# A change to a kernel

A Trainium2 kernel in raw Bass. Each change is traced through the code before it is run; then its result is given, and at the end why.

## The inputs

From the reference program:

~~~python
D_MODEL = 2048
BATCH = 1
SEQ = 256
DEPTH = 2
CHUNK = 64
N_MIXERS = 2
Q_BLOCK = 128
MLA_HEADS = 16
QK_NOPE = 128
QK_ROPE = 64
V_HEAD = 128
Q_LORA = 512
KV_LORA = 512
ROPE_THETA = 10000.0
MLA_QK = QK_NOPE + QK_ROPE
MLA_WIDTH = MLA_HEADS * V_HEAD
MLA_IN = Q_LORA + KV_LORA + QK_ROPE + MLA_WIDTH
ML_HEADS = 8
ML_QK = 128
ML_V = 256
ML_QK_WIDTH = ML_HEADS * ML_QK
ML_WIDTH = ML_HEADS * ML_V
CONV_W = 4
ML_IN = 2 * ML_QK_WIDTH + 2 * ML_WIDTH + 2 * ML_HEADS + ML_WIDTH
ALPHA = (2 * DEPTH) ** 0.25
BETA = (8 * DEPTH) ** -0.25
EPS = 1e-6
DEPTH_2 = 1
HEAD_DIM = 128
N_HEADS_A = D_MODEL // 256
N_KV_A = max(1, N_HEADS_A // 4)
N_HEADS_B = D_MODEL // 256
GRID_W = 64
NA_ROWS = 8
NA_COLS = 16
ROPE_AXIS_DIM = HEAD_DIM // 2
D_FF = -(-(8 * D_MODEL) // (3 * 256)) * 256
NORM_EPS = 1e-6
D_IN = sum(IN_SPLITS)
_drawn_inputs = setup_inputs
def setup_inputs(seed=0):
    out = dict(first_inputs(seed))
    for name, value in second_inputs(seed + 1).items():
        if name != "x":
            out[name + "_2"] = value
    return out
def setup_inputs(seed=0):
    import zlib
    import numpy as np
    out = dict(_drawn_inputs(seed))
    spreads = {}
    factors = {'mla_q_norm': 8.0,
     'mla_kv_norm': 8.0,
     'ml_conv_b': 8.0,
     'ml_head_norm': 8.0,
     'b_ada_2': 3.21,
     'norm1_w_2': 8.0,
     'q_norm_w_2': 8.0,
     'k_norm_w_2': 8.0,
     'nat_rpb_2': 8.0,
     'norm2_w_2': 3.644}
    for name, (base, spread) in spreads.items():
        noise = np.random.default_rng([zlib.crc32(name.encode()), seed]).standard_normal(out[name].shape)
        drawn = base * np.exp(spread * noise) if base else spread * noise
        out[name] = __import__('jax').numpy.asarray(drawn.astype(out[name].dtype))
    for name, factor in factors.items():
        out[name] = (out[name] * factor).astype(out[name].dtype)
    return out
~~~

## The kernel

This version passes the check below. Parts that the changes do not touch are left out, as marked.

~~~python
from contextlib import ExitStack
import concourse.bass as bass
from concourse import mybir
import numpy as np
ALU = mybir.AluOpType
ACT = mybir.ActivationFunctionType
AX_X = mybir.AxisListType.X
F32 = mybir.dt.float32
F32R = mybir.dt.float32r
I32 = mybir.dt.int32
P = 128
SEQ = 256
# ... lines 13 to 16 left out
HALF = 512
# ... lines 18 to 27 left out
GRID_W, NA_COLS, REL_R, REL_C = 64, 16, 6, 31
# ... lines 29 to 62 left out
TURN_PLAN = (
    "c:dve kr@0:act krt@0:act krT@0:act z1@1:act cT@0:split8 qr@1:act qn0@0:act qn1@1:act qrT@0:dve kn0@1:dve "
    "kn1@0:act v0@1:act v1@0:act z0@1:act mo0@1:dve mo1@0:dve "
    "ada1a@1:act x1Ta@1:split5 mlq@0:taps8 x1Tb:split4 mlk@1:taps8 mv0:act gates:dve mv1@1:act mo_0:act mo_1:act mz0:act mz1@0:act "
    "yTa:split8 lo0:dve yTb:split8 lo1@1:dve "
    "biasa:act biasb:act ada1:dve hTa@1:split5 qa:act hTb:split4 kva@1:act qb:act kb:act g1@1:act qaT@1:act kaT@1:act vb@0:act "
# ... lines 69 to 87 left out
LAST_BLOCK = {"c": B_Z, "z1": B_QR, "qr": B_QN, "qn0": B_QN + 4, "qn1": B_KN, "kn0": B_KN + 4, "kn1": B_V,
# ... lines 89 to 98 left out
BANKS_BEFORE = {_name: 4 * _n for _n, _name in enumerate(
    ("cT", "x1Ta", "x1Tb", "yTa", "yTb", "hTa", "hTb", "mTa", "mTb", "h2Ta", "h2Tb"))}
# ... lines 101 to 104 left out
ADA_BESIDE = {"z1": 16, "kv": 12, "z0": 16, "mo0": 16, "mo1": 14, "mlq": 0, "mlk": 4, "mv0": 16, "mv1": 20, "mo_0": 18,
# ... lines 106 to 135 left out
def two_block_kernel(nc, positions, x, xT, pack, const, gate_b, qk_norm, rpbT, mla_w_in, mla_w_qb, mla_w_kvb,
# ... lines 137 to 140 left out
    with ExitStack() as ctx:
# ... lines 142 to 213 left out
        ones = at("ones", 204.5, [P, P])
# ... lines 215 to 260 left out
        ps = ctx.enter_context(nc.psum_tensor("ps", [P, 8 * HALF], F32))
        w_landed = [sem(f"w_landed{i}") for i in range(RING)]
        hi_ready, lo_ready = sem("hi_ready"), sem("lo_ready")
        block_done = sem("block_done")
# ... lines 265 to 303 left out
        def grp(name):
            return GROUP[name] * 4 * HALF
        def T(name, tok, w=COLS):
            g = grp(name) + tok * 2 * HALF
# ... lines 308 to 451 left out
        def _(pool):
# ... lines 453 to 507 left out
            pool.wait_ge(tile_split, SPLIT_BASE["hTa"] + 5)
# ... lines 509 to 517 left out
        def _(act):
# ... lines 519 to 545 left out
            def turn(name):
                act.wait_ge(*complete(name))
                return grp(name)
# ... lines 549 to 565 left out
            def operand_part(names, part, event, gain, shift):
                name = names[part]
                g = grp(name)
# ... lines 569 to 610 left out
            def key_rope_before(b):
                if b == 9:
                    act.wait_ge(*complete("kr"))
                    nc.scalar.copy(krf[:, :], ps[0:ROPE, grp("kr"):grp("kr") + SEQ]).then_inc(freed_sem["act"], 1)
# ... lines 615 to 623 left out
            each_tok("z1", lambda t: z_tok[:, t, COLS:], ACT.Silu)
            g = grp("cT")
# ... lines 626 to 691 left out
            whole("ada1a", mods[:, 0, :], width=16)
# ... lines 693 to 700 left out
            def conv_before(q):
                g = grp(("mlq", "mlk")[q])
# ... lines 703 to 758 left out
            for name, k0, b0, b1 in (("yTa", 0, 3, 8), ("yTb", 8, 8, 16)):
                for k in range(8):
                    if k % 2 == 0:
                        bank_turned(name, k // 2)
                    o = grp(name) + k * SEQ
# ... lines 764 to 791 left out
            operand_part(("hTa", "hTb"), 0, "h_full", *modulated)
            rest_blocks(B_QA, 4, 8)
            operand_part(("hTa", "hTb"), 1, "h_full", *modulated)
# ... lines 795 to 864 left out
            for name in ("mTa", "mTb"):
                g = grp(name)
# ... lines 867 to 891 left out
            def ffn_hi(p):
                act.wait_ge(ev("ffn_turned"), p + 1)
                g = grp(f"ffn{p}")
# ... lines 895 to 928 left out
        def _(dve):
# ... lines 930 to 977 left out
            def turn(name):
                dve.wait_ge(*complete(name))
                return grp(name)
# ... lines 981 to 983 left out
            def rsqrt(n, scale, src, event=None, at=0):
                a, y, t = ra[:, at:at + n], ry[:, at:at + n], rt[:, at:at + n]
                if n == 1:
# ... lines 987 to 990 left out
                    for _i in range(3):
# ... lines 992 to 994 left out
                        if event is not None and _i == 2:
# ... lines 996 to 1004 left out
                for _i in range(3):
# ... lines 1006 to 1008 left out
                    if event is not None and _i == 2:
# ... lines 1010 to 1065 left out
            nc.vector.memset(ones[:, :], 1.0).then_inc(ev("ones"), 1)
# ... lines 1067 to 1122 left out
            rest(B_Z, 16, "z1", [skip] * 9 + [rope_k])
            first3(B_QR)
            g = grp("cT")
# ... lines 1126 to 1171 left out
            def mla_gated(h):
                after(inverse[h])
                dve.wait_ge(A1["summed"], h + 1)
                if h == 0:
                    dve.wait_ge(freed_sem["act"], FREED["z1"][1])
# ... lines 1177 to 1220 left out
            def quarter(name, tok, c, event):
                dve.wait_ge(*event)
                for cc in c:
                    xs = X[:, tok, COLS + cc * HALF:COLS + (cc + 1) * HALF]
                    o = grp(name) + (2 * tok + cc) * HALF
# ... lines 1226 to 1268 left out
            def conv_before(q):
                g = grp(("mlq", "mlk")[q])
# ... lines 1271 to 1392 left out
            def split_y(name, k0):
                for k in range(8):
                    dve.wait_ge(M2["hi"], k0 + (k | 1) + 1)
                    o = grp(name) + k * SEQ
# ... lines 1397 to 1582 left out
            for name in ("mTa", "mTb"):
                g = grp(name)
# ... lines 1585 to 1623 left out
            def ffn_product(p):
                up = gate_up(grp(f"ffn{p}"))[:, :, 1, :]
# ... lines 1626 to 1628 left out
            def ffn_lo(p):
                g = grp(f"ffn{p}")
# ... lines 1631 to 1665 left out
            def last_quarter(c):
                dve.wait_ge(*(complete("down1") if c else (ev("down1_three"), 1)))
                cols_ = slice(COLS + c * HALF, COLS + (c + 1) * HALF)
                o = grp("down1") + (2 + c) * HALF
# ... lines 1670 to 1682 left out
        def _(pe):
            mm = nc.tensor.matmul
            def start(name):
# ... lines 1686 to 1688 left out
                return grp(name)
            def done(ins):
                ins.then_inc(turn_done, 1)
            def token_part(g, n_rows, H, L, b, tok, per_block=1, sub=0, cs=None, row=None):
                k = b * per_block + sub
                xh, xl = (m[:, k if row is None else row, tok * P:(tok + 1) * P] for m in (H, L))
                for x, w, first in ((xh, hi, k == 0), (xh, lo, False), (xl, hi, False)):
                    for c in cs or range(COLS // per_block // HALF):
                        o = g + (2 * tok + c) * HALF
                        c0 = (sub + c) * HALF
                        ins = mm(ps[:, o:o + HALF], x, w[:, b % RING, c0:c0 + HALF], start=first,
                                 stop=(k == n_rows - 1 and x is xl), skip_group_check=True)
                return ins
            def token_major(name, n0, nb, H, L, need=None, width=COLS, per_block=1, blocks=None,
                            then=lambda b: None, half_done=False):
                b0, b1 = blocks or (0, nb)
                g = start(name) if b0 == 0 else grp(name)
                for b in range(b0, b1 - RING if half_done else b1):
                    pe.wait_ge(lo_ready, n0 + b + 1)
                    for sub in range(per_block):
                        if need is not None:
                            pe.wait_ge(*need(b * per_block + sub))
                        for tok in range(TOK):
                            ins = token_part(g, nb * per_block, H, L, b, tok, per_block, sub)
                    ins.then_inc(block_done, 1)
                    then(b)
                if half_done:
                    for b in range(b1 - RING, b1):
                        pe.wait_ge(lo_ready, n0 + b + 1)
                        if need is not None:
                            pe.wait_ge(*need(b))
                        ins = token_part(g, nb, H, L, b, 0)
                    ins.then_inc(ev(name + "_half"), 1)
                    if half_done == "quarters":
                        for b in range(b1 - RING, b1):
                            ins = token_part(g, nb, H, L, b, 1, cs=(0,))
                        ins.then_inc(ev(name + "_three"), 1)
                    for b in range(b1 - RING, b1):
                        token_part(g, nb, H, L, b, 1, cs=(1,) if half_done == "quarters" else None) \
                            .then_inc(block_done, 1)
            def feature_block(g, k, j, H, L, first, last):
                for m in range(8):
                    for w, x, lead in ((hi, H, True), (hi, L, False), (lo, H, False)):
                        o = g + m * SEQ
                        ins = mm(ps[:, o:o + SEQ], w[:, j, m * P:(m + 1) * P], x(k),
                                 start=first and lead and m % 2 == 0, stop=last and w is lo, skip_group_check=True)
                ins.then_inc(block_done, 1)
            def feature_major(name, n0, nb, H, L, need=None, blocks=None):
                b0, b1 = blocks or (0, RING)
                g = start(name) if b0 == 0 else grp(name)
                for b in range(b0, b1):
                    pe.wait_ge(lo_ready, n0 + b + 1)
                    if need is not None:
                        pe.wait_ge(*need(b))
                    feature_block(g, b, b % RING, lambda k: H[:, k, :], lambda k: L[:, k, :], b == 0, b == nb - 1)
                if nb > RING and blocks is None:
                    with pe.Fori(1, nb // RING) as gg:
                        for j in range(RING):
                            pe.wait_ge(lo_ready, RING * gg + (n0 + j + 1))
                            feature_block(g, RING * gg + j, j, lambda k: H[:, bass.ds(k, 1), :].rearrange(flat),
                                          lambda k: L[:, bass.ds(k, 1), :].rearrange(flat), False, True)
            def small_linear(name, n, count):
                g = start(name)
                pe.wait_ge(ev("small_lo"), count)
                for k in range(KD):
                    for w, x in ((small_hi, XH), (small_hi, XL), (small_lo, XH)):
                        ins = mm(ps[0:n, g:g + SEQ], w[:, k, 0:n], x[:, k, :],
                                 start=(k == 0 and w is small_hi and x is XH),
                                 stop=(k == KD - 1 and w is small_lo), skip_group_check=True)
                done(ins)
            def transposes(name, tiles, waits={}):
                g = start(name)
                for n, (o, src) in enumerate(tiles):
                    if n in waits:
                        pe.wait_ge(*waits[n])
                    ins = nc.tensor.transpose(ps[0:src.shape[1], g + o:g + o + P], src, ident[:, :])
                    if name in BANKS_BEFORE and n % 4 == 3:
                        ins.then_inc(tiles_turned, 1)
                if name not in BANKS_BEFORE:
                    done(ins)
            def turn_first(name, src, ready, order):
                g = grp(name)
                ends = order[3::4] if order[0][1] != order[1][1] else order[1::2] if order[0][1] == TOK - 1 else ()
                for k, tok in order:
                    if k == 0:
                        pe.wait_ge(*ready[tok])
                    o = g + k * SEQ + tok * P
                    ins = nc.tensor.transpose(ps[:, o:o + P], src[:, tok, k * P:(k + 1) * P], ident[:, :])
                    if (k, tok) in ends:
                        ins.then_inc(tiles_turned, 1)
            def chunks_ready(name):
                return lambda k: (tile_split, SPLIT_BASE[name] + (k + 1 if k < 2 else k // 2 + 2))
# ... lines 1781 to 1787 stand in the diff
                    small_linear("kr", ROPE, 1)
                if b == 7:
                    g = start("krt")
                    pe.wait_ge(ev("ident"), 16)
                    pe.wait_ge(freed_sem["act"], FREED["kr"][1])
                    for tok in range(TOK):
                        ins = nc.tensor.transpose(ps[:, g + 2 * tok * HALF:g + 2 * tok * HALF + ROPE],
                                                  krf[:, tok * P:(tok + 1) * P], ident[0:ROPE, 0:ROPE])
                    done(ins)
                if b == 13:
                    pe.wait_ge(ev("k_roped"), 1)
                    transposes("krT", [(tok * P, krr_tok[:, tok].rearrange(flat)) for tok in range(TOK)])
            token_major("z1", B_Z, 16, XH, XL, then=key_rope_after)
            transposes("cT", operand_tiles(c_tok, 0))
            token_major("qr", B_QR, 4, CH, CL, lambda k: (tile_split, k + 1))
            for q in range(2):
                feature_major(f"qn{q}", B_QN + 4 * q, 4, CH, CL)
            CHv, CLv = CH[:, 4:8, :], CL[:, 4:8, :]
            pe.wait_ge(ev("q_roped"), 2)
            transposes("qrT", [(k * SEQ + tok * P, qrr_tok[:, tok, 2 * k:2 * k + 2, :].rearrange(flat))
                               for k in range(8) for tok in range(TOK)])
            for q in range(2):
                feature_major(f"kn{q}", B_KN + 4 * q, 4, CHv, CLv, lambda k: (tile_split, k + 5))
            for q in range(2):
                token_major(f"v{q}", B_V + 4 * q, 4, CHv, CLv)
            def mla_scores(h):
                if h:
                    pe.wait_ge(A1["exped"], h)
                else:
                    pe.wait_ge(ev("krT_zero"), 2)
                    pe.wait_ge(freed_sem["act"], FREED["v1"][1])
                hd = mla_head(h)
                for blk, (o, nk) in enumerate(MLA_UNITS):
                    t = slice(blk * P, (blk + 1) * P)
                    dst = ps[:, mla_score + o:mla_score + o + nk]
                    mm(dst, qT[:, hd, t], kT[:, hd, 0:nk], start=(blk == 0), stop=False, skip_group_check=True)
                    ins = mm(dst, qrT[:, hd // 2, t], krT[:, hd % 2, 0:nk], start=False, stop=True,
                             skip_group_check=True)
                ins.then_inc(A1["scored"], 1)
            def mla_turns(h):
                pe.wait_ge(A1["exped"], h + 1)
                if h:
                    pe.wait_ge(A1["copied"], h)
                for n in range(3):
                    ins = nc.tensor.transpose(ps[:, mla_turned + n * P:mla_turned + (n + 1) * P],
                                              prob[:, h % 2, n * P:(n + 1) * P], ident[:, :])
                ins.then_inc(A1["turned"], 1)
            def mla_values(h):
                pe.wait_ge(A1["copied"], h + 1)
                if h:
                    pe.wait_ge(A1["scaled"], h)
                hd = mla_head(h)
                for n, (tok, keys) in enumerate(((0, 0), (1, 0), (1, 1))):
                    o = mla_value + tok * P
                    ins = mm(ps[:, o:o + P], probT[:, n * P:(n + 1) * P], v_tok[:, keys, hd * P:(hd + 1) * P],
                             start=(n == 0), stop=(tok == keys), skip_group_check=True)
                ins.then_inc(A1["summed"], 1)
            def mla_backs(h):
                pe.wait_ge(A1["scaled"], h + 1)
                if h:
                    pe.wait_ge(A1["lo"], h)
                for tok in range(TOK):
                    ins = nc.tensor.transpose(ps[:, mla_back + tok * P:mla_back + (tok + 1) * P],
                                              y_tok[:, (2 * h + tok) % 4, :], ident[:, :])
                ins.then_inc(A1["backed"], 1)
            def mla_step(k, part):
                if part == 0:
                    if 1 <= k < MLA_H + 1:
                        mla_turns(k - 1)
                    if k < MLA_H:
                        mla_scores(k)
                else:
                    if 2 <= k < MLA_H + 2:
                        mla_backs(k - 2)
                    if 1 <= k < MLA_H + 1:
                        mla_values(k - 1)
            def z_part(b, tok):
                if tok == 0:
                    pe.wait_ge(lo_ready, B_Z0 + b + 1)
                ins = token_part(grp("z0"), 16, XH, XL, b, tok)
                if tok:
                    ins.then_inc(block_done, 1)
                elif b == 15:
                    ins.then_inc(ev("z0_half"), 1)
            def out_part(b, tok):
                if tok == 0:
                    pe.wait_ge(lo_ready, B_MO + b + 1)
                    pe.wait_ge(A1["lo"], b + 1)
                if b == 0 and tok == 0:
                    pe.wait_ge(ev("z0_freed0"), 1)
                if b == 0 and tok == 1:
                    pe.wait_ge(freed_sem["act"], FREED["z0"][1])
                ins = token_part(grp("mo0"), 16, YH, YL, b, tok, row=mla_head(b))
                if tok:
                    ins.then_inc(block_done, 1)
            start("z0")
            for slot in range(16):
                if slot < 12:
                    for tok in range(TOK):
                        z_part(slot, tok)
                else:
                    tok, pair = divmod(slot - 12, 2)
                    for b in (12 + 2 * pair, 13 + 2 * pair):
                        z_part(b, tok)
                mla_step(slot // 2, slot % 2)
            for slot in range(16):
                for part in range(2):
                    if slot < RING:
                        out_part(2 * (slot % 2) + part, slot // 2)
                    else:
                        out_part(slot, part)
                    mla_step(8 + slot, part)
            pe.wait_ge(A1["lo"], MLA_H)
            token_major("mo1", B_MO + 16, 16, YH, YL, half_done="quarters")
            def ada_columns(name, vecs, units, between=None):
                g = start(name)
                pe.wait_ge(ada_used, 16 * units)
                for n, vec in enumerate(vecs):
# ... lines 1906 to 1916 stand in the diff
            x1_tiles = chunks_ready("x1Ta")
            feature_major("mlq", B_CONV, 16, XH, XL, x1_tiles, blocks=(0, 5))
            pe.wait_ge(ev("normed0"), 2)
            pe.wait_ge(ev("normed1"), 2)
            transposes("x1Tb", operand_tiles(X, 8))
            feature_major("mlq", B_CONV, 16, XH, XL, x1_tiles, blocks=(5, 16))
            feature_major("mlk", B_CONV + 16, 16, XH, XL)
            token_major("mv0", B_VOZ, 16, XH, XL, then=lambda b: small_linear("gates", 40, 2) if b == 13 else None)
            for n, name in enumerate(("mv1", "mo_0", "mo_1")):
                token_major(name, B_VOZ + 16 * (n + 1), 16, XH, XL)
            def prepare_heads():
                pe.wait_ge(freed_sem["act"], FREED["mo_1"][1])
                pe.wait_ge(ev("exp_m"), 1)
                for n, src in enumerate((gi, gF)):
                    for tok in range(TOK):
                        o = 6 * HALF + 16 * n + 8 * tok
                        ins = nc.tensor.transpose(ps[:, o:o + 8], src[:, tok * P:(tok + 1) * P], ident[0:8, 0:8])
                ins.then_inc(M2["prep"], 1)
                pe.wait_ge(ev("select"), 16)
                pe.wait_ge(ev("qk"), 16)
            def head_scores(h):
                if h >= 1:
                    pe.wait_ge(M2["arg"], h)
                b = 4 * HALF
                mm(ps[:, b:b + SEQ], select[:, h, :], ge[:, :], start=True, stop=True,
                   skip_group_check=True).then_inc(M2["bc"], 1)
                if h >= 1:
                    pe.wait_ge(M2["w"], h)
                b = 5 * HALF
                kk, qq = qkT[:, h, 1, :], qkT[:, h, 0, :]
                mm(ps[:, b:b + SEQ], kk[:, 0:P], qq, start=True, stop=True, skip_group_check=True)
                mm(ps[:, b + SEQ:b + SEQ + P], kk[:, P:SEQ], qq[:, P:SEQ], start=True, stop=True,
                   skip_group_check=True).then_inc(M2["st"], 1)
            def head_values(h):
                pe.wait_ge(M2["w"], h + 1)
                d = decay[:, h % 2, :]
                for tok in range(TOK):
                    if h >= 1:
                        pe.wait_ge(M2["h"], 2 * (h - 1) + tok + 1)
                    else:
                        pe.wait_ge(M2["prepc"], 1)
                    b = (6 + tok) * HALF
                    parts = [(d[:, 0:P], 0)] if tok == 0 else [(d[:, P:SEQ], 0), (d[:, SEQ:SEQ + P], 1)]
                    for n, (w, s) in enumerate(parts):
                        ins = mm(ps[:, b:b + ML_V + 1], w, mv[:, s, h, :], start=(n == 0),
                                 stop=(n == len(parts) - 1), skip_group_check=True)
                    ins.then_inc(M2["pv"], 1)
            def heads_after(b):
                if b == 0:
                    prepare_heads()
                if b % 4 == 0:
                    head_scores(b // 4)
                if b % 4 == 3:
                    head_values(b // 4)
            token_major("mz0", B_VOZ + 64, 16, XH, XL, then=heads_after)
            token_major("mz1", B_VOZ + 80, 16, XH, XL, then=lambda b: heads_after(16 + b))
            pe.wait_ge(M2["w"], ML_H)
            pe.wait_ge(M2["y"], 8)
            transposes("yTa", operand_tiles(oz, 0), {8: (M2["h"], 15), 12: (M2["h"], 16)})
            y_tiles = lambda k: (tile_split, SPLIT_BASE["yTa"] + k + 1)
            token_major("lo0", B_LO, 16, XH, XL, y_tiles, blocks=(0, 6))
            pe.wait_ge(M2["y"], 16)
            transposes("yTb", operand_tiles(oz, 8))
            token_major("lo0", B_LO, 16, XH, XL, y_tiles, blocks=(6, 16))
            token_major("lo1", B_LO + 16, 16, XH, XL, half_done=True)
            def ada_row(name, units):
                g = start(name)
                pe.wait_ge(ada_used, 16 * units)
                for n in range(4):
                    ins = mm(ps[:, g + n * HALF:g + (n + 1) * HALF], ones[:, :], acc_g[:, n * HALF:(n + 1) * HALF],
                             start=True, stop=True, skip_group_check=True)
                done(ins)
            pe.wait_ge(ev("toep_r"), 1)
            pe.wait_ge(ev("rel_parts"), 1)
# ... lines 1991 to 1996 stand in the diff
                             rel_parts[:, :, :].rearrange(flat), start=True, stop=True, skip_group_check=True)
                done(ins)
            h_ready = [(ev("h_norm0"), 1), (ev("h_norm1"), 1)]
            first_token, second_token = ([(k, tok) for k in range(8)] for tok in range(TOK))
            ada_columns("ada1", (1,), 8)
            start("hTa")
            turn_first("hTa", h_norm, h_ready, first_token)
            turn_first("hTa", h_norm, h_ready, second_token)
            h_tiles = chunks_ready("hTa")
            token_major("qa", B_QA, 16, XH, XL, h_tiles, blocks=(0, 5))
            for tok in range(TOK):
                pe.wait_ge(ev(f"h_norm{tok}"), 2)
            transposes("hTb", operand_tiles(h_norm, 8))
            token_major("qa", B_QA, 16, XH, XL, h_tiles, blocks=(5, 16))
            token_major("kva", B_KVA, 8, XH, XL, per_block=2)
            feature_major("qb", B_QB, 16, XH, XL)
            feature_major("kb", B_KB, 16, XH, XL)
            def vb_after(b):
                if b == 6:
                    ada_row("g1", 12)
                if b == 9:
                    pe.wait_ge(ev("qk_roped"), 2)
                    transposes("qaT", [(h * SEQ + tok * P, qa_tok[:, tok, h, :]) for h in range(N_A)
                                       for tok in range(TOK)])
                if b == 11:
                    pe.wait_ge(ev("qk_roped"), 4)
                    transposes("kaT", [(h * SEQ + tok * P, kva_tok[:, tok, h, :]) for h in range(N_KV)
                                       for tok in range(TOK)])
            token_major("vb", B_VB, 16, XH, XL, then=vb_after)
            def blk_step(i):
                if i == 0:
                    pe.wait_ge(freed_sem["act"], FREED["vb"][1])
                if i < 32:
                    h, t = (i % 16) // 2, slice(i % 2 * P, (i % 2 + 1) * P)
                    q, k = (qbT[:, h, t], kbT[:, h, :]) if i < 16 else (qaT[:, h, t], kaT[:, h // (N_A // N_KV), :])
                    if i >= 2:
                        pe.wait_ge(A3["exped"], i - 1)
                    o = score_slot(i)
                    mm(ps[:, o:o + SEQ], q, k, start=True, stop=True, skip_group_check=True).then_inc(A3["scored"], 1)
                if i >= 4 and i % 2 == 0:
                    h = (i - 4) // 2
                    pe.wait_ge(A3["copied"], h + 1)
                    if h >= 1:
                        pe.wait_ge(A3["lo"], h)
                    o = value_slot
                    for t in range(TOK):
                        v = vb_tok[:, t, h * HD:(h + 1) * HD] if h < N_A \
                            else kva_tok[:, t, N_KV + (h - N_A) // (N_A // N_KV), :]
                        ins = mm(ps[:, o:o + SEQ], v, probT2[:, t, :], start=(t == 0), stop=(t == TOK - 1),
                                 skip_group_check=True)
                    ins.then_inc(A3["summed"], 1)
                if 2 <= i < 34:
                    u = i - 2
                    pe.wait_ge(A3["normed"], u + 1)
                    if u >= 2 and u % 2 == 0:
                        pe.wait_ge(A3["copied"], u // 2)
                    for t in range(TOK):
                        o = turn_slot + t * SEQ + u % 2 * P
                        ins = nc.tensor.transpose(ps[:, o:o + P], prob2[:, u % 3, t * P:(t + 1) * P], ident[:, :])
                    ins.then_inc(A3["turned"], 1)
            def gate_slot(slot):
                q, r = divmod(slot, 16)
                name, n0 = ("ga0", "ga1", "gb0")[q], B_MERGE + 16 * q
                g = grp(name)
                if not ((q < 2 and r >= 12) or (q > 0 and r < 4)):
                    pe.wait_ge(lo_ready, n0 + r + 1)
                    for tok in range(TOK):
                        ins = token_part(g, 16, XH, XL, r, tok)
                    ins.then_inc(block_done, 1)
                    return
                base = 12 if r >= 12 else 0
                tok, pair = divmod(r - base, 2)
                for b in (base + 2 * pair, base + 2 * pair + 1):
                    if tok == 0:
                        pe.wait_ge(lo_ready, n0 + b + 1)
                    if b == 0:
                        last = ("ga0", "ga1")[q - 1]
                        if tok == 0:
                            pe.wait_ge(ev(last + "_freed0"), 1)
                        else:
# ... lines 2077 to 2103 left out
            def turn_product(p):
                pe.wait_ge(ev("ffn_product"), p + 1)
                g = grp(f"ffn{p}")
# ... lines 2107 to 2129 left out
def shape_constants():
# ... lines 2131 to 2138 left out
    qc, kc = (np.arange(P) % GRID_W)[:, None], np.arange(GRID_W)[None]
    start = np.clip(qc - NA_COLS // 2, 0, GRID_W - NA_COLS)
    put("window", np.where((kc >= start) & (kc < start + NA_COLS), 0.0, NEG))
# ... lines 2142 to 2189 left out
~~~

## The check

Each version is built for the chip and then run in the instruction-level simulator with its race detector on. The run must end, and the outputs must be finite and agree with the reference within bounds. A version can fail by a data race, a semaphore race, a deadlock, NaN or inf, wrong values, a read of memory that it has not written, or a refusal by the build. The simulator fills memory that was never written with NaN and refuses most reads of bytes that still belong to an earlier tile. The race detector takes semaphore waits and drains, with what follows from them, as order. Queue order serves between TensorE's matmuls and transposes, except in the row-tile case below; on another engine it does not order a compute instruction's write after an earlier compute instruction's read, whatever the distance. It also counts as data races, when nothing orders them, two engines on one PSUM bank and 32-partition quadrant, reads included; two matmuls from different row tiles of one tiling mode into one bank and quadrant; and two Pool instructions in which different Q7 cores both read or both write the same 16 partitions, the cores being counted from each operand's start partition. A wait on an engine's compute instruction covers its earlier compute instructions. Most reads of SBUF or PSUM bytes last written under another tensor's name are refused, padding included.

## Change 1, to the kernel above

~~~diff
--- before.py
+++ after.py
@@ -1781,7 +1781,12 @@
             def operand_tiles(src, k0):
                 return [(k * SEQ + tok * P, src[:, tok, (k0 + k) * P:(k0 + k + 1) * P])
                         for k in range(8) for tok in range(TOK)]
+            def busy(name, n):
+                o = grp(name) + 3 * HALF
+                for _i in range(n):
+                    mm(ps[:, o:o + P], ones[:, :], ones[:, :], start=True, stop=True, skip_group_check=True)
             pe.wait_ge(ev("ones"), 1)
+            busy("z1", 22)
             token_major("c", B_C, 16, XH, XL, lambda k: (ev("x_lo"), k // 4 + 1))
             def key_rope_after(b):
                 if b == 4:
@@ -1906,11 +1911,14 @@
                     if n:
                         between()
                     for k in range(KD):
+                        if k % 4 == 0:
+                            busy(name, 1)
                         o = g + 16 * n + k
                         ins = mm(ps[:, o:o + 1], acc_s[:, vec, k * P:(k + 1) * P], ones[:, 0:1], start=True, stop=True,
                                  skip_group_check=True)
                 done(ins)
             ada_columns("ada1a", (0,), 4)
+            busy("ada1a", 4)
             start("x1Ta")
             x1_ready = [(ev("normed0"), 1), (ev("normed1"), 1)]
             turn_first("x1Ta", X, x1_ready, [(k, t) for k in range(8) for t in range(TOK)])
@@ -1991,6 +1999,8 @@
             for name, kc0, kc1 in (("biasa", 0, 40), ("biasb", 40, GRID_W)):
                 g = start(name)
                 for kc in range(kc0, kc1):
+                    if kc % 8 == 0 and not 30 <= kc < 40:
+                        busy(name, 1)
                     o = g + (kc - kc0) // 10 * HALF + (kc - kc0) % 10 * N_A * REL_R
                     c0 = GRID_W - 1 - kc
                     ins = mm(ps[:, o:o + N_A * REL_R], toep_r[:, c0:c0 + P],
~~~

### Trace

1. Hunks in order.
 - Hunk 1 adds `busy(name, n)`: n matmuls of `ones` [P,P] by `ones`, `start=True`, into `ps[:, o:o+P]` with `o = grp(name) + 3*HALF`, the fourth bank of the group. `busy("z1", 22)` runs after `pe.wait_ge(ev("ones"), 1)` and before the `c` turn.
 - Hunk 2 puts `busy(name, 1)` at every fourth k in `ada_columns`, and `busy("ada1a", 4)` after that turn's `done(ins)`, before `start("x1Ta")`.
 - Hunk 3 puts `busy(name, 1)` at kc = 0, 8, 16, 24 for biasa and 40, 48, 56 for biasb.
 No semaphore increment is added.

2. Groups. `GROUP[name] * 4 * HALF` gives banks 0-3 or 4-7. TURN_PLAN has no "@" for c and "z1@1:act". If "@1" named the group, z1 would be banks 4-7; but "kr@0", "krt@0", "krT@0", "z1@1", "cT@0", "qr@1" agree with that reading. The suffixes are not simply alternating, so they appear to name the group, or else a dependency; the parser is left out.

3. Operands. `ones` is [P,P] at 204.5, written by `memset(ones, 1.0).then_inc(ev("ones"), 1)`. PE already waits for it before the call, and `ones[:, :]` serves as lhsT in `ada_row`. Moving is 128 columns, output 128 fp32, within one bank. Legal shape and dtype: the pair ones/ones matches the dtype of `ones[:, 0:1]` as moving and `ones[:, :]` as stationary.

4. `busy("z1", 22)`: bank 3 of the z1 group, at kernel start. Nobody has read or written PSUM yet. Does z1 later start over it? `token_part` with k == 0 uses `start=first`, for tok=1, c=1: `o = g + 3*HALF`, the same bank, `start=True`, which overwrites all 512 columns. If z1's group were that of c, c's first matmuls do the same. PE-to-PE order holds by queue, with no row tiles apart. If kr shares that bank, its output is `g:g+SEQ`, bank 0 only. Harmless.

5. `ada_columns`: columns at `g + 16*n + k`, k to 15, in bank 0 of the group. For the `ada1a` call n = 0; `whole("ada1a", mods[:,0,:], width=16)` on ACT reads 16 columns from bank 0. Busy writes bank 3. Is bank 3 free at that time? `start(name)` precedes, and its body is left out, but it waits for the group's earlier turn. The predecessor in group 1 is mo0, with mo1 in group 0. If `start` waits for mo0's full release, bank 3 is free. The ordinary turns such as `mv0` write all four banks after the same `start`, so `start` must cover bank 3 unless the ada turns are treated otherwise.

6. `busy("ada1a", 4)` after `done(ins)`. ACT then reads ada1a bank 0 while PE writes bank 3 of that group: different banks, so no collision. When does another user own bank 3? Next is x1Ta, "x1Ta@1:split5": also group 1. PE issues busy before `start("x1Ta")`, and x1Ta transposes come later on PE. x1Ta tile k=7 goes to `g + 7*SEQ + ...`, bank 3; a transpose of fp32 overwrites. Readers of x1Ta wait on `tiles_turned`, incremented by transposes after busy, so their reads follow it by PE completion order.

7. Could a reader of mo0 still hold bank 3 of group 1? `quarter(name, tok, c, event)` reads `grp(name)+(2*tok+cc)*HALF` on DVE. For tok 1 and cc 1, `2*1+1 = 3`; its calls are in left-out lines. The `start("ada1a")` wait is expected to cover mo0's freed count. mo1 in group 0 is being read by `last`-style quarters concurrently, at banks 0-3, disjoint from 4-7.

8. Other `ada_columns` callers: "ada1" with `(1,)`, "ada1:dve" without "@", and possibly others in left-out lines. busy("ada1") sits after `start`, bank 3 of the group. The dve read takes bank 0 after `complete`.

9. Bias turns. biasa: kc 0..39, `(kc-kc0)//10 * HALF` gives banks 0,1,2,3; bank 3 gets kc 30..39 at offset `(kc%10)*48`, `N_A*REL_R = 8*6 = 48`. Busy writes columns 0..127 of bank 3 at kc 0, 8, 16, 24; kc = 32 is excluded by `not 30 <= kc < 40`. All land before kc = 30, whose `start=True` overwrites its own 48 columns; columns 0-127 are rewritten by kc 30, 31, 32. Nothing real is lost. biasb: kc 40..63, `(kc-40)//10` is 0,1,2, so bank 3 is unused; busy at 40, 48, 56 clobbers nothing. If the reader of biasb took bank 3 it would have read leftovers anyway.

10. Does `start=True` in bank 3 break an open accumulation? Zero regions are bank × quadrant; each bias and ada matmul is a closed single group in banks 0-2 or in bank 3 after busy. No open group shares bank 3.

11. Are `ones` values overwritten later? `ada_row` still uses it in g1, so it lives through the busy calls before that, and no DVE write after the memset is seen.

12. Weighing: the riskiest access is bank 3 written in `ada1a`, which rests on `start(name)` waiting for the whole group; its next user overwrites it by transposes in PE order. No printed line yields a fault. The forecast is a pass.

Verdict before the run: it passes the check (chance of passing: 86 in 100).

### Result

The version passed the check. It also gave the right result on a Trainium2 chip.

## Why change 1 passed

A near version failed with a data race:

~~~text
PsumBankConflict: PSUM bank conflict (core 0): DVE READ(ps) and the earlier PE WRITE(ps) both use PSUM bank 7, partitions 0-31, and nothing orders them: the earlier instruction is PE instruction #4306 and engine DVE is only synchronized with PE instructions through #4278.
Prior Instruction I-14843 :  PE Matmult out=[dt.float32@ps_set+3584:[[4096, 128], [1, 128]]] in=[dt.float32@ones_118_set:[[128, 128], [1, 128]], dt.float32@ones_118_set:[[128, 128], [1, 128]]] start_tensor_calc=True stop_tensor_calc=True tile_size=(128, 128) tile_position=(0, 0) 
[cut]
~~~

From that version to this one:

~~~diff
--- before.py
+++ after.py
@@ -2000,6 +2000,6 @@
                 g = start(name)
                 for kc in range(kc0, kc1):
-                    if kc % 8 == 0:
-                        busy("hTa", 1)
+                    if kc % 8 == 0 and not 30 <= kc < 40:
+                        busy(name, 1)
                     o = g + (kc - kc0) // 10 * HALF + (kc - kc0) % 10 * N_A * REL_R
                     c0 = GRID_W - 1 - kc
~~~

The most delicate place is the bias loop. There `busy(name, 1)` writes bank 3 of the bias turn's own group, directly after `g = start(name)`. The body of `start` is mostly left out, but its place as the gate to a group, and this pass, indicate that it waits until the group's earlier readers are done.

The near version called `busy("hTa", 1)` in that loop. The plan has `hTa@1`, and `grp("hTa") + 3 * HALF` is 2048 + 1536 = 3584, the `ps_set+3584` of the message: bank 7. `start("hTa")` stands only later, after `ada1`, so the wait passed for biasa, a turn of the other group, did not cover that bank. DVE was reading bank 7, ordered with PE only through #4278, while the busy matmul was #4306. The reader is likely that of `lo1@1:dve`; the message does not name the turn.

The deciding rule is in the check and in the PSUM page of the Trainium skill: two engines on one bank and quadrant need an order.

The guard `not 30 <= kc < 40` matters as well. At kc = 32 a busy write over columns 0 to 127 of bank 3 would wipe the results of kc 30 and 31, which sit at 0 to 95 (not run).

The trace in hindsight. The forecast was right. Step 9 came nearest: it recounted the banks and showed that the last busy write into biasa's bank 3, at kc = 24, precedes the real ones from kc = 30. It never asked whether an earlier turn's reader still held that bank when the bias turns began, which is what the near version got wrong. Steps 5 and 7 asked that question, for `ada1a` only. Steps 5, 7 and 8 rested on the left-out body of `start`, and step 2 on a guess about the "@" suffix. The message's offset 3584 for `hTa@1` supports that guess. The pass settles the doubts about bank 3 in the simulator, and the chip run gave the right result.

To carry over. When filler matmuls are added to keep TensorE busy, check that any earlier readers of the bank they write have been waited for, as by the `start` of its group, and that they land in a bank before the real results do. A write into a later turn's group can skip the wait for that group's readers.
